# A change to a kernel

A Trainium2 kernel in raw Bass. Each change is traced through the code before it is run; then its result is given, and at the end why.

## The inputs

From the reference program:

~~~python
D_MODEL = 2048
BATCH = 1
SEQ = 256
DEPTH = 1
CHUNK = 64
N_MIXERS = 4
CONV_KERNEL = 31
LN_EPS = 1e-5
RWKV_HEAD_DIM = 64
RWKV_HEADS = D_MODEL // RWKV_HEAD_DIM
DECAY_LORA = 96
AAA_LORA = 96
GATE_LORA = 256
GN_EPS = 64e-5
SHORT_KERNEL = 3
FOX_HEAD_DIM = 128
FOX_HEADS = D_MODEL // FOX_HEAD_DIM
Q_BLOCK = 128
D_FF = 4 * D_MODEL
RMS_EPS = 1e-6
HEAD_DIM = 128
N_GDN_HEADS = 8
N_MOBA_HEADS = 8
GDN_WIDTH = N_GDN_HEADS * HEAD_DIM
MOBA_WIDTH = N_MOBA_HEADS * HEAD_DIM
MIX_WIDTH = GDN_WIDTH + MOBA_WIDTH
IN_PROJ_WIDTH = 4 * GDN_WIDTH + 2 * N_GDN_HEADS + 3 * MOBA_WIDTH
GDN_CONV = 4
GDN_CHUNK = 64
MOBA_BLOCK = 256
MOBA_TOPK = 3
MOBA_Q_CHUNK = 64
REL_BUCKETS = 32
REL_MAX_DIST = 128
MEM_LEN = 256
N_XATTN_HEADS = 4
XATTN_WIDTH = N_XATTN_HEADS * HEAD_DIM
D_FF_2 = 5632
FFN_CONV = 3
EPS = 1e-6
NEG = -1e30
_drawn_inputs = setup_inputs
def setup_inputs(seed=0):
    out = dict(first_inputs(seed))
    for name, value in second_inputs(seed + 1).items():
        if name != "x":
            out[name + "_2"] = value
    return out
def setup_inputs(seed=0):
    import zlib
    import numpy as np
    out = dict(_drawn_inputs(seed))
    spreads = {}
    factors = {'norm1_g': 3.925,
     'norm2_g': 2.963,
     'cc_b_in': 3.185,
     'cc_ln_g': 3.297,
     'cc_ln_b': 3.362,
     'mix_norm_g_2': 3.254,
     'gdn_norm_g_2': 8.0,
     'moba_norm_g_2': 4.376,
     'xattn_norm_g_2': 8.0,
     'mem_norm_g_2': 8.0,
     'ffn_norm_g_2': 12.363,
     'ffn_conv_b_2': 18.167,
     'final_norm_g_2': 7.895}
    for name, (base, spread) in spreads.items():
        noise = np.random.default_rng([zlib.crc32(name.encode()), seed]).standard_normal(out[name].shape)
        drawn = base * np.exp(spread * noise) if base else spread * noise
        out[name] = __import__('jax').numpy.asarray(drawn.astype(out[name].dtype))
    for name, factor in factors.items():
        out[name] = (out[name] * factor).astype(out[name].dtype)
    return out
~~~

## The kernel

This version passes the check below. Parts that the changes do not touch are left out, as marked.

~~~python
from contextlib import ExitStack
import numpy as np
import concourse.bass as bass
from concourse import mybir
F32 = mybir.dt.float32
F32R = mybir.dt.float32r
ALU = mybir.AluOpType
ACT = mybir.ActivationFunctionType
AX = mybir.AxisListType
P = 128
T = 256
TT = T // P
# ... lines 13 to 18 left out
SLOT_K = 2
# ... lines 20 to 29 left out
CHUNK = 64
NCH = T // CHUNK
# ... lines 32 to 45 left out
MASKS = ["identity", "ones", "cumsum", "same_chunk", "causal_neg", "merge1"] + [f"merge{n}_t" for n in range(1, 7)]
BIAS_W = 384
def masks():
    i, j = np.arange(P)[:, None], np.arange(P)[None, :]
    same = (i // CHUNK) == (j // CHUNK)
    out = {
        "identity": i == j,
        "ones": np.ones((P, P), bool),
        "cumsum": same & (i <= j),
        "same_chunk": same,
# ... lines 56 to 75 left out
    at, n = {}, 0
    for name, tiles in VECTORS:
        at[name] = n
        n += tiles
    for name, tiles, taps in FILTERS:
        at[name] = n
# ... lines 82 to 84 left out
class Signal:
    def __init__(self, handle, step=1):
        self.handle, self.step, self.count, self.values, self.rehearsing = handle, step, 0, {}, True
    def mark(self, *key):
        self.count += self.step
        if key:
            self.values[key] = self.count
        return self.handle, self.step
    def note(self, *key):
        self.values[key] = self.count
    def at(self, *key):
        if self.rehearsing:
            return self.handle, self.values.get(key, 1)
        return self.handle, self.values[key]
# ... lines 99 to 106 left out
        before = self.holder.get(i)
        self.holder[i], self.place[key] = key, i
        return self.buffers[i], self.given.get(before, [])
    def at(self, *key):
        return self.buffers[self.place.get(key, 0)]
    def give(self, key, *signals):
        self.given[key] = [s.last() for s in signals]
class Threads:
# ... lines 115 to 118 left out
    def step(self):
# ... lines 120 to 122 left out
    def finish(self):
        while self.live:
            self.step()
# ... lines 126 to 161 left out
WIDE_K = SLOT_K * COLS // PAIR
class Kernel:
    def __init__(self, nc, stack, dram):
        self.nc, self.stack, self.dram = nc, stack, dram
        self.signals = []
        self.pe_done, self.act_done, self.dve_done, self.pool_done = (
            self.new_signal(n) for n in ("pe_done", "act_done", "dve_done", "pool_done"))
# ... lines 169 to 171 left out
        self.landed = {n: self.new_signal(f"{n}_landed", 16) for n in (
            "masks", "columns", "more masks", "filters", "one_hot", "bias_neg", "rel_bias", "w_ba", "heads", "bias")}
# ... lines 174 to 176 left out
        self.rings = [self.acc, self.bank, self.sq, self.tmp, self.gate, self.glu, self.ffn_pad, self.ffn_gate] = [
            Ring(b) for b in (self.acc_buf, self.bank_buf, self.sq_buf, self.tmp_buf, self.gate_buf, self.glu_buf,
                              self.ffn_pad_buf, self.ffn_gate_buf)]
        self.rewind()
    def new_signal(self, name, step=1):
        self.signals.append(Signal(self.stack.enter_context(self.nc.semaphore(name)), step))
# ... lines 183 to 189 left out
    def m(self, name):
        return self.mask[:, MASKS.index(name), :]
    def buffers(self):
# ... lines 193 to 206 left out
        rows = self.sbuf("rows", [P, 2, T])
        self.row = {norm: rows[:, i % 2, :] for i, norm in enumerate(NORMS)}
# ... lines 209 to 213 left out
        self.bank_buf = [self.psum(f"small{i}", [P, 512]) for i in range(4)]
# ... lines 215 to 229 left out
        self.inputs = [self.sbuf(f"heads{g}", [P, 4, CT, T]) for g in range(2)]
# ... lines 231 to 254 left out
        self.decay, self.a, self.a_t, self.u_t, self.qk_t = ([self.work[:, n, t] for t in range(TT)] for n in range(5))
        flat = lambda n: self.work[:, n].rearrange("p t h n -> p (t h n)")
        self.qk_squares = [flat(n).rearrange("p (h t) -> p h t", h=CT) for n in (1, 2)]
        off = self.sq_buf[0].rearrange("p k t -> p (k t)").rearrange("p (t h n) -> p t h n", t=TT, h=CT)
        self.off = [off[:, t] for t in range(TT)]
# ... lines 260 to 282 left out
    def plan(self):
# ... lines 284 to 291 left out
        def wide(key, name, col, k0=0, n=D, in_turn=False):
            steps, rows = [], range(k0, k0 + n, WIDE_K * P)
            for s, half in [(s, half) for s in range(len(rows)) for half in range(2)] if in_turn else [
                    (s, half) for half in range(2) for s in range(len(rows))]:
                steps.append((half, s, len(self.parts)))
                c = col + half * PAIR
                self.parts.append([d[name][rows[s]:rows[s] + WIDE_K * P, c:c + PAIR].rearrange("(k p) n -> p k n", p=P)])
                self.on_pool.append(False)
            self.order[key] = [(half, s, i, s == len(rows) - 1) for half, s, i in steps]
# ... lines 301 to 307 left out
        product(("keys",), "w_xkv_2", 0, 0)
# ... lines 309 to 345 left out
def by_head(bank):
    return bank.rearrange("p (h n) -> p h n", h=CT)
def four(mask):
    return mask.unsqueeze(1).broadcast_to([P, CT, P])
def cut(t):
    return slice(t * P, (t + 1) * P)
# ... lines 352 to 368 left out
def dve_lo(k, dve, i):
# ... lines 370 to 372 left out
    dve.tensor_tensor(k.w_lo[i % SPLIT], k.w_raw[i % RAW], k.w_hi[i % SPLIT].bitcast(F32), ALU.subtract).then_inc(
        *k.dve_done.mark("w_lo", i))
def pool_lo(k, pool, i):
# ... lines 376 to 378 left out
    pool.tensor_tensor(k.w_lo[i % SPLIT], k.w_raw[i % RAW], k.w_hi[i % SPLIT].bitcast(F32), ALU.subtract).then_inc(
        *k.pool_done.mark("w_lo", i))
def pe_product(k, pe, key, x, ready, tokens_out=False, k_tiles=range(KT), held=None, opening=True, closing=True,
# ... lines 382 to 384 left out
        psum, free = k.acc.take(held)
        for f in free:
            pe.wait_ge(*f)
    psum = k.acc.at(held)
    for s, i in enumerate(k.slots[key]):
        hi, lo = k.w_hi[i % SPLIT], k.w_lo[i % SPLIT]
        pe.wait_ge(*k.lo_done(i))
        for part in range(TT if tokens_out else CT):
            for kk in range(SLOT_K):
                n_k = s * SLOT_K + kk
                kt = k_tiles[n_k]
                if part == 0 and kt % every == 0:
                    for made in ready(kt // every):
                        pe.wait_ge(*made)
                if tokens_out:
                    out, t = psum[:, part * COLS:(part + 1) * COLS], cut(part)
                    triples = [(x.hi[:, kt, t], hi[:, kk, :]), (x.lo[:, kt, t], hi[:, kk, :]), (x.hi[:, kt, t], lo[:, kk, :])]
                    opens = True
                else:
                    out, n = psum[:, part * T:(part + 1) * T], cut(part)
                    triples = [(hi[:, kk, n], x.hi[:, kt, :]), (hi[:, kk, n], x.lo[:, kt, :]), (lo[:, kk, n], x.hi[:, kt, :])]
# ... lines 406 to 413 left out
        k.pe_beside.step()
def pe_plain_product(k, pe, key, x, ready, tokens_out=False):
    psum, free = k.acc.take(key)
    for f in free:
        pe.wait_ge(*f)
    for s, i in enumerate(k.slots[key]):
        w = k.w_raw[i % RAW]
        pe.wait_ge(*k.w_landed[i % RAW].at(i))
        for part in range(TT if tokens_out else CT):
            for kk in range(SLOT_K):
                kt = s * SLOT_K + kk
                if part == 0 and kt % CT == 0:
                    for made in ready(kt // CT):
                        pe.wait_ge(*made)
                first, final = kt == 0, kt == KT - 1
                if tokens_out:
                    done = pe.matmul(psum[:, part * COLS:(part + 1) * COLS], x[:, kt, cut(part)], w[:, kk, :], start=first,
                                     stop=final, skip_group_check=True)
                else:
                    done = pe.matmul(psum[:, part * T:(part + 1) * T], w[:, kk, cut(part)], x[:, kt, :],
# ... lines 434 to 437 left out
        k.pe_beside.step()
def pe_wide_product(k, pe, key, x, ready, k_tiles=range(KT), every=CT):
    for half, s, i, last in k.order[key]:
# ... lines 441 to 444 left out
        psum = k.acc.at(*key, half)
        hi, lo = k.w_hi_wide[i % SPLIT], k.w_lo_wide[i % SPLIT]
        pe.wait_ge(*k.lo_done(i))
        for part in range(PT):
            for kk in range(WIDE_K):
                kt = k_tiles[s * WIDE_K + kk]
                if part == 0 and kt % every == 0:
                    for made in ready(kt // every):
                        pe.wait_ge(*made)
                out, n = psum[:, part * 2 * T:(part + 1) * 2 * T], cut(part)
                pe.matmul(out, hi[:, kk, n], x.both[:, kt].rearrange("p a t -> p (a t)"), start=s == 0 and kk == 0, stop=False,
                          skip_group_check=True)
                done = pe.matmul(out[:, 0:T], lo[:, kk, n], x.hi[:, kt, :], start=False, stop=last and kk == WIDE_K - 1,
# ... lines 458 to 462 left out
        k.pe_beside.step()
def act_wide_product(k, act, key, evict=None):
    for half, s, i, last in k.order[key]:
# ... lines 466 to 468 left out
        k.act_beside.step()
def dve_wide_product(k, dve, key, evict=None):
    for half, s, i, last in k.order[key]:
# ... lines 472 to 474 left out
        k.dve_beside.step()
def pool_wide_product(k, pool, key):
    for half, s, i, last in k.order[key]:
        pool_lo(k, pool, i + SPLIT)
        k.pool_beside.step()
# ... lines 480 to 485 left out
def dve_second_row(k, dve, out, key, half):
    dve.wait_ge(*k.act_done.at("first row", *key, half))
    dve.tensor_tensor(out, out, two_rows(k.acc.at(*key, half))[1], ALU.add).then_inc(*k.dve_done.mark("rows added", *key, half))
# ... lines 489 to 500 left out
def act_product(k, act, key, evict=None):
    for i in k.slots[key]:
# ... lines 503 to 505 left out
        k.act_beside.step()
def dve_product(k, dve, key, evict=None):
    for i in k.slots[key]:
# ... lines 509 to 511 left out
        k.dve_beside.step()
def pool_product(k, pool, key):
    for i in k.slots[key]:
        pool_lo(k, pool, i + SPLIT)
        k.pool_beside.step()
# ... lines 517 to 519 left out
def dve_part(k, dve, x, g, n, src, name):
    hi = x.hi[:, g * CT:g * CT + n, :]
    dve.wait_ge(*k.act_done.at("hi", name, g))
    dve.tensor_tensor(x.lo[:, g * CT:g * CT + n, :], src, hi.bitcast(F32), ALU.subtract).then_inc(
# ... lines 524 to 527 left out
def dve_pair(k, dve, x, n, src, name):
    hi = x.hi[:, n * PT:(n + 1) * PT, :]
    dve.wait_ge(*k.act_done.at("hi", name, n))
    dve.tensor_tensor(x.lo[:, n * PT:(n + 1) * PT, :], src, hi.bitcast(F32), ALU.subtract).then_inc(*k.dve_done.mark("lo", name, n))
# ... lines 532 to 558 left out
def pe_total(k, pe, norm):
    bank, free = k.bank.take("total", norm)
# ... lines 561 to 563 left out
    pe.matmul(bank[:, 0:T], k.m("ones"), k.square_sum[0][:, 0:T], start=True, stop=True).then_inc(*k.pe_done.mark("total", norm))
# ... lines 565 to 577 left out
        done = dve.scalar_tensor_tensor(out=out[:, t, :], in0=src[:, t, :], scalar=k.col(gain, g * CT + t), in1=k.row[norm],
                                        op0=ALU.mult, op1=ALU.mult)
# ... lines 580 to 599 left out
def dve_residual(k, dve, key, b, acc, before, bias=None):
# ... lines 601 to 606 left out
        done = dve.tensor_tensor(x, x, y, ALU.add)
# ... lines 608 to 621 left out
        done = act.activation(x.hi[:, n, :], k.x[:, n, :], ACT.Copy, scale=gain_column(k, gain, n))
    done.then_inc(*k.act_done.mark("hi", norm, b, half))
    k.act_done.note("hi", norm, b)
def dve_prepare(k, dve, norm, b, gain, x, half=None):
    dve.wait_ge(*k.act_done.at("hi", norm, b, half))
    for n in tiles_of(b, half):
        done = dve.scalar_tensor_tensor(out=x.lo[:, n, :], in0=k.x[:, n, :], scalar=gain_column(k, gain, n),
                                        in1=x.hi[:, n, :].bitcast(F32), op0=ALU.mult, op1=ALU.subtract)
# ... lines 630 to 647 left out
def sp_conformer(k, sp):
    d = k.dram
    def load_x(g):
        tiles = slice(g * CT, (g + 1) * CT)
# ... lines 652 to 660 left out
    for g in range(CT):
        sp_load(k, sp, RAW + g)
        tiles = slice(g * CT, (g + 1) * CT)
# ... lines 664 to 669 left out
def pe_sum_of_squares(k, pe, norm, n_before):
    yield from idle(n_before)
    bank, free = k.bank.take("total", norm)
# ... lines 673 to 676 left out
    pe.matmul(bank[:, 0:T], k.m("ones"), k.squares[:, 0, :], start=True, stop=True).then_inc(*k.pe_done.mark("total", norm))
# ... lines 678 to 688 left out
def pe_conformer(k, pe):
    k.pe_beside.start(pe_sum_of_squares(k, pe, "norm1", 4))
    def mem_column():
        yield from idle(26)
        bank, free = k.bank.take("mem column")
# ... lines 694 to 696 left out
        for t in range(TT):
            done = pe.transpose(bank[:, cut(t)], k.row["mem_norm"][:, cut(t)], k.m("identity"))
        done.then_inc(*k.pe_done.mark("mem column"))
        yield
    def bias_rows():
        yield from idle(30)
        bank, free = k.bank.take("bias rows")
# ... lines 704 to 708 left out
        pe.matmul(bank[0:NM, 0:BIAS_W], k.rel, k.hot, start=True, stop=True).then_inc(*k.pe_done.mark("bias rows"))
        yield
    def add_to_mean(b):
        bank = k.bank.at("mean")
        pe.wait_ge(*k.dve_done.at("u", b))
        for t in range(b * PT, (b + 1) * PT):
            done = pe.matmul(bank[:, 0:T], k.m("ones"), k.u[:, t, :], start=t == 0, stop=t == KT - 1)
# ... lines 716 to 731 left out
    def sums_of_layer_norm():
# ... lines 733 to 737 left out
        bank, free = k.bank.take("variance")
# ... lines 739 to 741 left out
        for t in range(PT):
            done = pe.matmul(bank[:, 0:T], k.m("ones"), k.squares[:, t, :], start=t == 0, stop=t == PT - 1)
        done.then_inc(*k.pe_done.mark("variance"))
        yield
    pe_plain_product(k, pe, ("keys",), k.mem_scaled, lambda g: [k.act_done.at("scaled", "mem_norm", g)])
# ... lines 747 to 751 left out
def act_conformer(k, act):
# ... lines 753 to 767 left out
    def square(norm, g, src):
        part = slice(g * CT, (g + 1) * CT)
# ... lines 770 to 802 left out
        psum = k.acc.at(("cc_in", b))
# ... lines 804 to 807 left out
    for b in range(D // PAIR):
# ... lines 809 to 811 left out
        if b == 5:
            act.wait_ge(*k.dve_done.at("bias rows"))
# ... lines 814 to 818 left out
    act_product(k, act, ("keys",))
# ... lines 820 to 830 left out
    for b in range(D // PAIR):
        part = slice(b * PT, (b + 1) * PT)
        act.wait_ge(*k.dve_done.at("centred", b))
        act.activation(k.squares[:, part, :], k.u[:, part, :], ACT.Square).then_inc(*k.act_done.mark("squares", "layer_norm", b))
    act.wait_ge(*k.pe_done.at("variance"))
    act.activation(k.row["layer_norm"], k.bank.at("variance")[:, 0:T], ACT.Sqrt, bias=k.eps[:, 1:2], scale=1.0 / D).then_inc(
        *k.act_done.mark("root", "layer_norm"))
    k.bank.give(("variance",), k.act_done)
    def silu(b):
        part = slice(b * PT, (b + 1) * PT)
        act.wait_ge(*k.dve_done.at("row applied", b))
        for n in range(b * PT, (b + 1) * PT):
            done = act.activation(k.u[:, n, :], k.u[:, n, :], ACT.Silu, scale=k.col("cc_ln_g", n), bias=k.col("cc_ln_b", n))
        done.then_inc(*k.act_done.mark("silu", b))
        act.wait_ge(*k.act_done.last())
        act.activation(k.conv_operand.hi[:, part, :], k.u[:, part, :], ACT.Copy).then_inc(*k.act_done.mark("hi", "conv_out", b))
    first = k.slots["cc_out", 0][0]
    silu(0)
    act_hi(k, act, first)
    silu(1)
    silu(2)
    act_hi(k, act, first + 1)
    silu(3)
    act_hi(k, act, first + 2)
    values()
    silu(4)
    act_hi(k, act, first + 3)
    for b in range(5, D // PAIR):
        silu(b)
    for b in range(CT):
        act_product(k, act, ("cc_out", b), lambda: act_next(k, act, "norm2", b, k.h, ("cc_in", D // PAIR - 1), ("cc_out", b),
                                                                    "norm2_g"))
def act_next(k, act, norm, b, x, target_free, key, gain=None):
    if x is not None:
# ... lines 865 to 870 stand in the diff
    dve_sum_of_squares(k, dve, "norm1")
    dve_row(k, dve, "norm1")
    dve.wait_ge(*k.dve_done.at("row", "norm1"))
    for g in range(CT):
        hg = k.normed[:, g * CT:(g + 1) * CT, :]
        dve.wait_ge(*k.pe_done.at("used", 2 * g + 1))
        dve.tensor_tensor(hg, hg, spread_row(k.row["norm1"], CT), ALU.mult).then_inc(*k.dve_done.mark("normed", g))
    def bias_rows():
        dve.wait_ge(*k.pe_done.at("bias rows"))
        dve.wait_ge(*k.landed["bias_neg"].at(0))
        dve.tensor_tensor(k.neg, k.neg, k.bank.at("bias rows")[0:NM, 0:BIAS_W], ALU.add).then_inc(*k.dve_done.mark("bias rows"))
        k.bank.give(("bias rows",), k.dve_done)
        yield
    def mem_squares():
        dve_sum_of_squares(k, dve, "mem_norm")
        yield
    def convolve(b):
        src = k.glu.at(b)
        dve.wait_ge(*k.dve_done.at("glu", b))
        for j in range(CONV_K):
            for t in range(PT):
                n = b * PT + t
                out, tap, w = k.u[:, n, :], src[:, t, j:j + T], k.col("cc_dw", n * CONV_K + j)
                if j == 0:
                    dve.tensor_scalar(out, tap, w, k.col("cc_dw_b", n), ALU.mult, ALU.add).then_inc(*k.dve_done.mark("tap", t, b, j))
                else:
                    dve.wait_ge(*k.dve_done.at("tap", t, b, j - 1))
                    dve.scalar_tensor_tensor(out=out, in0=tap, scalar=w, in1=out, op0=ALU.mult, op1=ALU.add).then_inc(
                        *k.dve_done.mark("tap", t, b, j))
            if j % 4 == 3:
# ... lines 901 to 904 left out
        psum = k.acc.at(("cc_in", 0))
# ... lines 906 to 948 left out
    def keys():
        dve.wait_ge(*k.pe_done.at("keys"))
        dve_times_row(k, dve, "mem_norm", k.mem_k, k.acc.at(("keys",)), "keys")
        k.acc.give((("keys",),), k.dve_done)
    for b in range(D // PAIR):
        dve_product(k, dve, ("cc_in", b), lambda: glu(b))
    dve_product(k, dve, ("keys",), keys)
# ... lines 956 to 962 left out
    for b in range(D // PAIR):
        ub = k.u[:, b * PT:(b + 1) * PT, :]
        dve.wait_ge(*k.act_done.at("mean"))
        dve.tensor_tensor(ub, ub, spread_row(k.mean, PT), ALU.subtract).then_inc(*k.dve_done.mark("centred", b))
# ... lines 967 to 975 left out
    def low(b):
        part = slice(b * PT, (b + 1) * PT)
        dve.wait_ge(*k.act_done.at("hi", "conv_out", b))
        hi = k.conv_operand.hi[:, part, :].bitcast(F32)
        dve.tensor_tensor(k.conv_operand.lo[:, part, :], k.u[:, part, :], hi, ALU.subtract).then_inc(
# ... lines 981 to 1002 left out
        before = [k.act_done.at("squares", "norm1", b), k.x_landed[b].at(0)]
# ... lines 1004 to 1060 left out
def dve_mlp(k, dve):
    def scale(c, b, half):
# ... lines 1063 to 1065 left out
        dve.wait_ge(*k.dve_done.at("rows added", "w1", c, b, half))
# ... lines 1067 to 1074 left out
        before = [k.dve_done.at("added", "w2", c - 1, b, half)] if c else [k.act_done.at("squares", "norm2", b)]
# ... lines 1076 to 1091 left out
def pe_two_norms(k, pe):
    bank, free = k.bank.take("total", "mix_norm")
    for f in free:
        pe.wait_ge(*f)
    for n, name in enumerate(("mix_norm", "final1")):
        pe.wait_ge(*k.dve_done.at("sums", name))
        done = pe.matmul(bank[:, n * T:(n + 1) * T], k.m("ones"), k.square_sum[n][:, 0:T], start=True, stop=True)
# ... lines 1099 to 1129 left out
def pe_gates(k, pe):
# ... lines 1131 to 1133 left out
    bank, free = k.bank.take("token column")
# ... lines 1135 to 1137 left out
    for t in range(TT):
        done = pe.transpose(bank[:, cut(t)], k.row["mix_norm"][:, cut(t)], k.m("identity"))
    done.then_inc(*k.pe_done.mark("token column"))
    yield
    bank, free = k.bank.take("b and a")
# ... lines 1143 to 1148 left out
    for kt in range(KT):
        wide = slice(kt * n, kt * n + P)
        for j, (w, x) in enumerate([(k.w_ba_hi, k.h.hi), (k.w_ba_hi, k.h.lo), (k.w_ba_lo, k.h.hi)]):
            done = pe.matmul(bank[:, 0:T], w[:, wide], x[:, kt, :], start=kt == 0 and j == 0, stop=kt == KT - 1 and j == 2)
# ... lines 1153 to 1155 left out
    bank, free = k.bank.take("b and a turned")
    for f in free:
        pe.wait_ge(*f)
    pe.wait_ge(*k.act_done.at("b and a rows"))
    for t in range(TT):
        done = pe.transpose(bank[:, t * n:(t + 1) * n], k.ba_rows[:, cut(t)], k.m("identity")[0:n, 0:n])
# ... lines 1162 to 1165 left out
    bank, free = k.bank.take("sums of g")
# ... lines 1167 to 1169 left out
    for t in range(TT):
        pe.matmul(bank[:, t * NG:(t + 1) * NG], k.m("cumsum"), k.g[:, t, :], start=True, stop=True)
        pe.matmul(bank[:, (TT + t) * NG:(TT + t + 1) * NG], k.m("same_chunk"), k.g[:, t, :], start=True, stop=True)
# ... lines 1173 to 1175 left out
    for odd, at in ((0, bank[:, NCH * NG:]), (1, ends)):
        r = half_of(odd)
        for t in range(TT):
            done = pe.matmul(at[:, t * NG:(t + 1) * NG], k.m("ones")[r], k.g[r, t, :], start=True, stop=True)
    done.then_inc(*k.pe_done.mark("sums of g"))
    yield
def act_gates(k, act):
# ... lines 1183 to 1185 left out
    act.wait_ge(*k.landed["heads"].at(0))
# ... lines 1187 to 1196 left out
    act.activation(k.ba_rows, k.bank.at("b and a")[0:n, 0:T], ACT.Copy).then_inc(*k.act_done.mark("b and a rows"))
# ... lines 1198 to 1214 left out
    act.activation(ab, ab, ACT.Ln, bias=k.m("ones")[:, 0:1]).then_inc(*k.act_done.mark("softplus log"))
# ... lines 1216 to 1227 left out
def dve_gates(k, dve):
    n = 2 * NG
    yield
    dve.wait_ge(*k.act_done.at("w_ba_hi"))
    dve.tensor_tensor(k.w_ba_lo[:, 0:KT * n], k.w_ba, k.w_ba_hi[:, 0:KT * n].bitcast(F32), ALU.subtract).then_inc(
        *k.dve_done.mark("w_ba_lo"))
    yield from idle(5)
    wide = lambda v: v.unsqueeze(1).broadcast_to([P, TT, NG])
    e, ab, sp = k.small[:, 0], k.small[:, 1], k.small[:, 2]
    dve.wait_ge(*k.act_done.at("b and a columns"))
    dve.wait_ge(*k.landed["heads"].at(0))
    dve.tensor_tensor(e, k.ba[:, :, NG:2 * NG], wide(k.dt_bias), ALU.add).then_inc(*k.dve_done.mark("a plus bias"))
    dve.wait_ge(*k.act_done.at("beta exp"))
    dve.tensor_scalar(k.beta, k.beta, 1.0, None, ALU.add).then_inc(*k.dve_done.mark())
    dve.wait_ge(*k.dve_done.last())
    dve.reciprocal(k.beta, k.beta).then_inc(*k.dve_done.mark("beta"))
    dve.wait_ge(*k.act_done.at("softplus log"))
    dve.scalar_tensor_tensor(out=sp, in0=e, scalar=0.0, in1=ab, op0=ALU.max, op1=ALU.add).then_inc(*k.dve_done.mark())
    dve.wait_ge(*k.act_done.at("a"))
    dve.wait_ge(*k.dve_done.last())
    dve.scalar_tensor_tensor(out=k.g, in0=sp, scalar=-1.0, in1=wide(k.a_log), op0=ALU.mult, op1=ALU.mult).then_inc(
        *k.dve_done.mark("g"))
    yield
    yield
    bank = k.bank.at("sums of g")
    upto = bank[:, 0:TT * NG].rearrange("p (t n) -> p t n", t=TT)
    whole = bank[:, TT * NG:2 * TT * NG].rearrange("p (t n) -> p t n", t=TT)
    dve.wait_ge(*k.pe_done.at("sums of g"))
    dve.tensor_copy(k.cum, upto).then_inc(*k.dve_done.mark("cum"))
    dve.wait_ge(*k.act_done.at("ends"))
    dve.wait_ge(*k.dve_done.last())
    dve.tensor_tensor(k.k_decay, whole, k.cum, ALU.subtract).then_inc(*k.dve_done.mark("k_decay log"))
# ... lines 1260 to 1270 stand in the diff
            pe.wait_ge(*f)
        return bank
    yield
    bank = open_bank("sums of squares", g)
    for n, name in enumerate("qk"):
        pe.wait_ge(*k.act_done.at("squares", name, g))
        for t in range(TT):
            for h in heads:
                i = (n * TT + t) * CT + h
                done = pe.matmul(bank[:, i:i + 1], k.qk_squares[n][:, h, cut(t)], k.m("ones")[:, 0:1], start=True, stop=True)
    done.then_inc(*k.pe_done.mark("sums of squares", g))
    yield
# ... lines 1283 to 1299 stand in the diff
        bank = open_bank("a turned", g, t)
        pe.wait_ge(*k.dve_done.at("a", g, t))
        for h in heads:
            done = pe.transpose(bank[:, cut(h)], k.a[t][:, h, :], k.m("identity"))
        done.then_inc(*k.pe_done.mark("a turned", g, t))
        bank = open_bank("qk turned", g, t)
        pe.wait_ge(*k.dve_done.at("qk", g, t))
        for h in heads:
            done = pe.transpose(bank[:, cut(h)], k.qk_t[t][:, h, :], k.m("identity"))
        done.then_inc(*k.pe_done.mark("qk turned", g, t))
        yield
    for t in range(TT):
        bank = open_bank("k turned", g, t)
        for h in heads:
            done = pe.transpose(bank[:, cut(h)], kt[:, h, cut(t)], k.m("identity"))
        done.then_inc(*k.pe_done.mark("k turned", g, t))
    yield
    for n in LEVELS:
        for t in range(TT):
# ... lines 1319 to 1326 stand in the diff
            u, y = k.u_t[t], k.decay[t]
            pe.wait_ge(*k.act_done.at("y", g, n, t))
# ... lines 1329 to 1340 stand in the diff
        bank = open_bank("v", g, t)
        pe.wait_ge(*k.dve_done.at("u", g, 6, t))
        pe.wait_ge(*k.act_done.at("v turned", g))
        for h in heads:
            done = pe.matmul(bank[:, cut(h)], k.u_t[t][:, h, :], vb[:, t, h, :], start=True, stop=True)
        done.then_inc(*k.pe_done.mark("v", g, t))
        bank = open_bank("w", g, t)
        pe.wait_ge(*k.act_done.at("kb", g, t))
        for h in heads:
            done = pe.matmul(bank[:, cut(h)], k.kb[:, t, h, :], k.u_t[t][:, h, :], start=True, stop=True)
        done.then_inc(*k.pe_done.mark("w", g, t))
    yield
    def from_state(c):
        t, r, tok = c // TT, half_of(c), slice(c * CHUNK, (c + 1) * CHUNK)
        bank = open_bank("carried", g, c)
        pe.wait_ge(*k.dve_done.at("state", g, c - 1))
        pe.wait_ge(*k.act_done.at("w", g, t))
        for h in heads:
            done = pe.matmul(bank[r, cut(h)], k.a_t[t][:, h, r], k.state[:, h, :], start=True, stop=True)
        done.then_inc(*k.pe_done.mark("carried", g, c))
        bank = k.bank.at("inter", g, t) if c == 3 else open_bank("inter", g, t)
        for h in heads:
            done = pe.matmul(bank[r, cut(h)], qt[:, h, tok], k.state[:, h, :], start=True, stop=True)
        done.then_inc(*k.pe_done.mark("inter", g, c))
    def grown(c):
        t, r = c // TT, half_of(c)
        bank = open_bank("grown", g, c)
        if c:
            pe.wait_ge(*k.dve_done.at("v new", g, c))
        else:
            pe.wait_ge(*k.act_done.at("v", g, t))
        pe.wait_ge(*k.dve_done.at("kd", g, t))
        for h in heads:
            done = pe.matmul(bank[:, cut(h)], k.kd[r, t, h, :], k.a[t][r, h, :], start=True, stop=True)
        done.then_inc(*k.pe_done.mark("grown", g, c))
    def intra(t):
        bank = open_bank("intra", g, t)
        pe.wait_ge(*k.dve_done.at("v new", g, 2 * t + 1))
        pe.wait_ge(*k.act_done.at("qk turned", g, t))
        for h in heads:
            done = pe.matmul(bank[:, cut(h)], k.qk_t[t][:, h, :], k.a[t][:, h, :], start=True, stop=True)
# ... lines 1382 to 1398 left out
def act_delta(k, act, g):
    heads = range(CT)
    hs = slice(g * CT, (g + 1) * CT)
# ... lines 1402 to 1408 left out
    for t in range(TT):
        for h in heads:
            c = g * CT + h
            act.activation(k.u_t[t][:, h, :], k.m("cumsum"), ACT.Copy, scale=k.g[:, t, c:c + 1]).then_inc(
                *k.act_done.mark("g by column", g, t))
    yield
    bank = k.bank.at("sums of squares", g)
# ... lines 1416 to 1423 left out
    for t in range(TT):
        d = k.decay[t]
        act.wait_ge(*k.dve_done.at("decay log", g, t))
        for h in heads:
# ... lines 1428 to 1432 left out
    for t in range(TT):
        act.wait_ge(*k.pe_done.at("a turned", g, t))
        act.activation(k.a_t[t], by_head(k.bank.at("a turned", g, t)), ACT.Copy).then_inc(*k.act_done.mark("a turned", g, t))
        k.bank.give(("a turned", g, t), k.act_done)
        act.wait_ge(*k.pe_done.at("qk turned", g, t))
        act.activation(k.qk_t[t], by_head(k.bank.at("qk turned", g, t)), ACT.Copy).then_inc(*k.act_done.mark("qk turned", g, t))
        k.bank.give(("qk turned", g, t), k.act_done)
        yield
    for t in range(TT):
        bank = k.bank.at("k turned", g, t)
        act.wait_ge(*k.pe_done.at("k turned", g, t))
        act.wait_ge(*k.dve_done.at("factors", g))
        for h in heads:
            c = g * CT + h
            act.activation(k.kb[:, t, h, :], bank[:, cut(h)], ACT.Copy, scale=k.beta_decay[:, t, c:c + 1]).then_inc(
                *k.act_done.mark("kb", g, t))
    yield
    for n in LEVELS:
        for t in range(TT):
# ... lines 1452 to 1454 left out
            else:
                act.wait_ge(*k.pe_done.at("u step", g, n - 1, t))
            act.activation(k.decay[t], by_head(k.bank.at("y", g, n, t)), ACT.Copy).then_inc(*k.act_done.mark("y", g, n, t))
# ... lines 1458 to 1460 left out
    for t in range(TT):
        act.wait_ge(*k.pe_done.at("v", g, t))
        act.activation(k.a[t], by_head(k.bank.at("v", g, t)), ACT.Copy).then_inc(*k.act_done.mark("v", g, t))
        k.bank.give(("v", g, t), k.act_done)
        act.wait_ge(*k.pe_done.at("w", g, t))
        act.activation(k.a_t[t], by_head(k.bank.at("w", g, t)), ACT.Copy).then_inc(*k.act_done.mark("w", g, t))
        k.bank.give(("w", g, t), k.act_done)
    yield
    def inter(t):
        bank, rows = k.bank.at("inter", g, t), slice(0, P) if t else slice(CHUNK, P)
        act.wait_ge(*k.pe_done.at("inter", g, 2 * t + 1))
        for h in heads:
            c = g * CT + h
            act.activation(k.o[g][rows, t, h, :], bank[rows, cut(h)], ACT.Copy, scale=k.grown[rows, t, c:c + 1]).then_inc(
# ... lines 1475 to 1485 left out
    for t in range(TT):
        act.wait_ge(*k.dve_done.at("o", g, t))
        for h in heads:
# ... lines 1489 to 1499 left out
def dve_delta(k, dve, g):
    heads = range(CT)
    hs = slice(g * CT, (g + 1) * CT)
# ... lines 1503 to 1513 left out
    for t in range(TT):
        dve.wait_ge(*k.act_done.at("g by column", g, t))
        for h in heads:
            c = g * CT + h
            u = k.u_t[t][:, h, :]
# ... lines 1519 to 1522 left out
    for t in range(TT):
        dve.wait_ge(*k.pe_done.at("rows", g, t))
        dve.tensor_tensor(k.decay[t], four(k.m("causal_neg")), by_head(k.bank.at("rows", g, t)), ALU.subtract).then_inc(
            *k.dve_done.mark("decay log", g, t))
        k.bank.give(("rows", g, t), k.dve_done)
    yield
    for t in range(TT):
        bank = k.bank.at("kk", g, t)
# ... lines 1531 to 1533 left out
        for h in heads:
            c = g * CT + h
            done = dve.scalar_tensor_tensor(out=k.a[t][:, h, :], in0=bank[:, cut(h)], scalar=k.beta_unit[:, t, c:c + 1],
# ... lines 1537 to 1540 left out
        dve.tensor_tensor(k.qk_t[t], by_head(k.bank.at("qk", g, t)), k.decay[t], ALU.mult).then_inc(*k.dve_done.mark("qk", g, t))
        k.bank.give(("qk", g, t), k.dve_done)
        yield
    yield
    yield
    for t in range(TT):
        a, at, u = k.a[t], k.a_t[t], k.u_t[t]
        dve.wait_ge(*k.act_done.at("a turned", g, t))
        for src, mask, out, name in ((at, "merge1_t", u, "u"), (a, "merge1", a, "inv")):
            dve.tensor_tensor(out, src, four(k.m(mask)), ALU.mult).then_inc(*k.dve_done.mark())
            dve.wait_ge(*k.dve_done.last())
            dve.scalar_tensor_tensor(out=out, in0=out, scalar=-1.0, in1=four(k.m("identity")), op0=ALU.mult, op1=ALU.add).then_inc(
                *k.dve_done.mark(name, g, 1, t))
    for t in range(TT):
        bank = k.bank.at("k turned", g, t)
        dve.wait_ge(*k.act_done.at("kb", g, t))
        for h in heads:
            c = g * CT + h
            done = dve.tensor_scalar(k.kd[:, t, h, :], bank[:, cut(h)], k.k_decay[:, t, c:c + 1], None, ALU.mult)
        done.then_inc(*k.dve_done.mark("kd", g, t))
        k.bank.give(("k turned", g, t), k.dve_done)
    yield
    for n in LEVELS:
        yield
        for t in range(TT):
            inv, u = k.a[t], k.u_t[t]
            if n < 6:
                dve.wait_ge(*k.pe_done.at("inv step", g, n, t))
                dve.wait_ge(*k.dve_done.at("inv", g, n - 1, t))
                dve.tensor_tensor(inv, inv, by_head(k.bank.at("inv step", g, n, t)), ALU.subtract).then_inc(
                    *k.dve_done.mark("inv", g, n, t))
# ... lines 1572 to 1578 stand in the diff
    state = k.state
    def v_new(c):
        t, r = c // TT, half_of(c)
        v = k.a[t]
        dve.wait_ge(*k.pe_done.at("carried", g, c))
        dve.wait_ge(*k.act_done.at("v", g, t))
        dve.tensor_tensor(v[r], v[r], by_head(k.bank.at("carried", g, c))[r], ALU.subtract).then_inc(*k.dve_done.mark("v new", g, c))
        k.bank.give(("carried", g, c), k.dve_done)
    def grow(c):
        t, bank = c // TT, k.bank.at("grown", g, c)
        dve.wait_ge(*k.pe_done.at("grown", g, c))
        if c == 0:
            dve.tensor_copy(state, by_head(bank)).then_inc(*k.dve_done.mark("state", g, c))
        else:
            dve.wait_ge(*k.pe_done.at("inter", g, c))
            for h in heads:
                done = dve.scalar_tensor_tensor(out=state[:, h, :], in0=state[:, h, :], scalar=k.ends[:, t, c % TT, g * CT + h:g * CT + h + 1],
                                                in1=bank[:, cut(h)], op0=ALU.mult, op1=ALU.add)
            done.then_inc(*k.dve_done.mark("state", g, c))
        k.bank.give(("grown", g, c), k.dve_done)
    def out(t):
        o, bank = k.o[g][:, t], by_head(k.bank.at("intra", g, t))
        dve.wait_ge(*k.pe_done.at("intra", g, t))
        dve.wait_ge(*k.act_done.at("inter", g, t))
        if t == 0:
            first, rest = slice(0, CHUNK), slice(CHUNK, P)
            dve.tensor_copy(o[first], bank[first]).then_inc(*k.dve_done.mark())
            dve.tensor_tensor(o[rest], o[rest], bank[rest], ALU.add).then_inc(*k.dve_done.mark("o", g, t))
        else:
# ... lines 1608 to 1635 left out
        done = dve.tensor_tensor(k.o[g][:, t], k.o[g][:, t], factor, ALU.mult)
# ... lines 1637 to 1639 left out
def pool_delta(k, pool, g):
    yield from idle(6)
    for n in LEVELS:
        for t in range(TT):
# ... lines 1644 to 1648 left out
            pool.tensor_tensor(k.off[t], k.a_t[t], four(k.m(f"merge{n}_t")), ALU.mult).then_inc(*k.pool_done.mark("off", g, n, t))
# ... lines 1650 to 1652 left out
def pe_turn(k, pe, name, g, src, ready):
    for half in range(2):
        bank, free = k.bank.take(name, g, half)
# ... lines 1656 to 1658 left out
        for n in range(CT):
            h, t = half * 2 + n // TT, n % TT
            done = pe.transpose(bank[:, cut(n)], src(t, h), k.m("identity"))
# ... lines 1662 to 1668 left out
def pe_moba(k, pe, h):
    g, own = h // CT, slice(h * HD, (h + 1) * HD)
    q, keys = k.mq[g][:, h % CT, :], k.mk[g][:, h % CT, :]
# ... lines 1672 to 1674 left out
        bank, free = k.bank.take(*key)
# ... lines 1676 to 1678 left out
    bank = open_bank("moba", "scores", h)
    pe.wait_ge(*k.dve_done.at("moba", g))
    pe.wait_ge(*k.dve_done.at("moba", 2 + g))
    for t in range(TT):
        done = pe.matmul(bank[:, t * P:t * P + (t + 1) * P], q[:, cut(t)], keys[:, 0:(t + 1) * P], start=True, stop=True)
# ... lines 1684 to 1687 left out
    bank = open_bank("moba", "turned", h)
    pe.wait_ge(*k.act_done.at("moba", "exp", h))
    for i, (t, n, at) in enumerate(blocks):
        done = pe.transpose(bank[:, cut(i)], e[:, at:at + P], k.m("identity"))
    done.then_inc(*k.pe_done.mark("moba", "turned", h))
    yield
    bank = open_bank("moba", "out", h)
    pe.wait_ge(*k.act_done.at("moba", "turned", h))
    pe.wait_ge(*k.act_done.at("moba", 4 + g))
    for i, (t, n, at) in enumerate(blocks):
        done = pe.matmul(bank[:, cut(t)], p_t[:, cut(i)], k.v_own[:, n, own], start=n == 0, stop=n == t)
    done.then_inc(*k.pe_done.mark("moba", "out", h))
    yield
def act_moba(k, act, h):
# ... lines 1702 to 1706 left out
    for t in range(TT):
        seg = slice(t * P, t * P + (t + 1) * P)
# ... lines 1709 to 1715 left out
    bank = k.bank.at("moba", "out", h)
    act.wait_ge(*k.pe_done.at("moba", "out", h))
    act.activation(k.mq[g][:, h % CT, :], bank[:, 0:T], ACT.Copy).then_inc(*k.act_done.mark())
    for t in range(TT):
        act.activation(e[:, cut(t)], bank[:, cut(t)], ACT.Square, accum_out=small[:, 2, t:t + 1]).then_inc(
# ... lines 1721 to 1723 left out
def dve_moba(k, dve, h):
# ... lines 1725 to 1732 left out
    for t in range(TT):
        seg = slice(t * P, t * P + (t + 1) * P)
# ... lines 1735 to 1746 left out
def pe_moba_norm(k, pe, g):
    yield
    pe_turn(k, pe, "moba norm", g, lambda t, h: k.mq[g][:, h, cut(t)], k.dve_done.at("moba normed", g))
# ... lines 1750 to 1760 left out
def dve_moba_norm(k, dve, g):
    hs = slice(g * CT, (g + 1) * CT)
# ... lines 1763 to 1769 left out
    rows = k.mq[g].rearrange("p h (t n) -> p (h t) n", t=TT)
    factor = root.rearrange("p h t -> p (h t)").unsqueeze(2).broadcast_to([P, CT * TT, HD])
    dve.tensor_tensor(rows, rows, factor, ALU.mult).then_inc(*k.dve_done.mark("moba normed", g))
# ... lines 1773 to 1775 left out
def in_turn(heads, depth):
    waiting, live = list(heads), []
# ... lines 1778 to 1800 left out
def pe_mixer(k, pe):
    def turn_v(g):
        yield from idle(TURN_AFTER - 1)
        for t in range(TT):
# ... lines 1805 to 1808 left out
            for h in range(CT):
                done = pe.transpose(bank[:, cut(h)], k.z[g][:, h, cut(t)], k.m("identity"))
# ... lines 1811 to 1837 left out
def act_mixer(k, act):
    d = k.dram
    def start():
# ... lines 1841 to 1844 left out
        act.dma_start(k.dt_bias, d["dt_bias"].partition_broadcast(P)).then_inc(*k.landed["heads"].mark(0))
        act.dma_start(k.a_log, d["a_log"].partition_broadcast(P)).then_inc(*k.landed["heads"].mark(0))
# ... lines 1847 to 1851 left out
    def turn_v(g):
        for t in range(TT):
            act.wait_ge(*k.pe_done.at("v turned", g, t))
            act.wait_ge(*k.dve_done.at("beta"))
            for h in range(CT):
                c = g * CT + h
                act.activation(k.v_beta[g][:, t, h, :], k.bank.at("v turned", g, t)[:, cut(h)], ACT.Copy,
# ... lines 1859 to 1862 left out
        psum = k.acc.at(("w_in", 3, g))
# ... lines 1864 to 1870 left out
        psum, half = k.acc.at(("moba", b)), k.v_own[:, :, (b - 4) * COLS:(b - 3) * COLS]
# ... lines 1872 to 1988 left out
def pe_cross(k, pe):
    def open_bank(*key):
        bank, free = k.bank.take(*key)
# ... lines 1992 to 1994 left out
    def scores(h):
        bank = open_bank("cross", "scores", h)
        pe.wait_ge(*k.dve_done.at("cross q", h))
        for t in range(TT):
            done = pe.matmul(bank[:, t * T:(t + 1) * T], k.cross_q[:, h, cut(t)], k.mem_k[:, h, :], start=True, stop=True)
        done.then_inc(*k.pe_done.mark("cross", "scores", h))
    def turned(h):
        bank = open_bank("cross", "turned", h)
        pe.wait_ge(*k.dve_done.at("cross", "shares", h))
        for n in range(TT):
            for t in range(TT):
                i, at = n * TT + t, t * T + n * P
                done = pe.transpose(bank[:, cut(i)], k.cross_e[h][:, at:at + P], k.m("identity"))
        done.then_inc(*k.pe_done.mark("cross", "turned", h))
    def out(h):
        bank = open_bank("cross", "out", h)
# ... lines 2011 to 2016 left out
    def first_heads():
# ... lines 2018 to 2021 left out
        bank = open_bank("cross column")
        pe.wait_ge(*k.dve_done.at("row", "xattn_norm"))
        for t in range(TT):
            done = pe.transpose(bank[:, cut(t)], k.row["xattn_norm"][:, cut(t)], k.m("identity"))
# ... lines 2026 to 2043 left out
def act_cross(k, act):
    def first_row(h):
        psum = k.acc.at("xq", h // 2)
        act.wait_ge(*k.pe_done.at("xq", h // 2))
        act.activation(k.cross_q[:, h, :], two_rows(psum)[0][:, h % 2, :], ACT.Copy).then_inc(*k.act_done.mark("xq first row", h))
    def exponentials(h):
# ... lines 2050 to 2052 left out
        for t in range(TT):
            seg = slice(t * T, (t + 1) * T)
# ... lines 2055 to 2094 left out
def dve_cross(k, dve):
    def second_row(h):
        q, psum = k.cross_q[:, h, :], k.acc.at("xq", h // 2)
# ... lines 2098 to 2112 left out
    def shares(h):
# ... lines 2114 to 2117 left out
        for t in range(TT):
            seg = slice(t * T, (t + 1) * T)
            dve.tensor_scalar(e[:, seg], e[:, seg], inv[:, t:t + 1], None, ALU.mult).then_inc(*k.dve_done.mark("cross", "shares", h))
    def low(h):
        hi = k.mid.hi[:, h, :]
        dve.wait_ge(*k.act_done.at("hi", "cross_out", h))
        dve.tensor_tensor(k.mid.lo[:, h, :], k.bank.at("cross", "out", h)[:, 0:T], hi.bitcast(F32), ALU.subtract).then_inc(
# ... lines 2125 to 2204 left out
def dve_ffn(k, dve):
# ... lines 2206 to 2224 left out
    def padded(c, half):
# ... lines 2226 to 2228 left out
        dve.wait_ge(*k.dve_done.at("rows added", "gate", c, half))
# ... lines 2230 to 2232 left out
    def hidden(c, half):
# ... lines 2234 to 2237 left out
        dve.wait_ge(*k.dve_done.at("rows added", "up", c, half))
# ... lines 2239 to 2247 left out
        before = [k.dve_done.at("added", "ffn_down", p - 1, b, half)] if p else [k.act_done.at("squares", "ffn_norm", b)]
# ... lines 2249 to 2278 left out
def sp_store(k, sp):
    for g in range(CT):
        tiles = slice(g * CT, (g + 1) * CT)
# ... lines 2282 to 2362 left out
~~~

## The check

Each version is built for the chip and then run in the instruction-level simulator with its race detector on. The run must end, and the outputs must be finite and agree with the reference within bounds. A version can fail by a data race, a semaphore race, a deadlock, NaN or inf, wrong values, a read of memory that it has not written, or a refusal by the build. The simulator fills memory that was never written with NaN and refuses most reads of bytes that still belong to an earlier tile. The race detector takes semaphore waits and drains, with what follows from them, as order. Queue order serves between TensorE's matmuls and transposes, except in the row-tile case below; on another engine it does not order a compute instruction's write after an earlier compute instruction's read, whatever the distance. It also counts as data races, when nothing orders them, two engines on one PSUM bank and 32-partition quadrant, reads included; two matmuls from different row tiles of one tiling mode into one bank and quadrant; and two Pool instructions in which different Q7 cores both read or both write the same 16 partitions, the cores being counted from each operand's start partition. A wait on an engine's compute instruction covers its earlier compute instructions. Most reads of SBUF or PSUM bytes last written under another tensor's name are refused, padding included.

## Change 1, to the kernel above

~~~diff
--- before.py
+++ after.py
@@ -865,6 +865,9 @@
         act_prepare(k, act, norm, b, x, target_free, k.dve_done.at("added", *key), gain)
     k.act_beside.start(after(1, act_squares_of_x(k, act, norm, b, k.dve_done.at("added", *key))))
 def dve_conformer(k, dve):
+    for bank in k.bank_buf:
+        dve.memset(bank, 0.0).then_inc(*k.dve_done.mark("banks cleared"))
+    k.bank.give(None, k.dve_done)
     dve.wait_ge(*k.landed["columns"].at(0))
     dve.tensor_tensor(k.double_gain, k.col("final_g", 0, KT), k.col("mix_norm_g_2", 0, KT), ALU.mult).then_inc(
         *k.dve_done.mark("double gain"))
@@ -1260,11 +1263,13 @@
     k.bank.give(("sums of g",), k.dve_done)
     yield
 LEVELS = range(2, 7)
+HALVES = [slice(0, CHUNK), slice(CHUNK, P)]
 def half_of(c):
     return slice((c % TT) * CHUNK, (c % TT + 1) * CHUNK)
 def pe_delta(k, pe, g):
     qt, kt, vb = k.q_t[g], k.k_t[g], k.v_beta[g]
     heads = range(CT)
+    in_halves = [(h, r) for h in heads for r in HALVES]
     def open_bank(*key):
         bank, free = k.bank.take(*key)
         for f in free:
@@ -1283,17 +1288,19 @@
     for t in range(TT):
         bank = open_bank("rows", g, t)
         pe.wait_ge(*k.dve_done.at("logs by column", g, t))
-        pe.matmul(bank, k.m("same_chunk"), k.u_t[t].rearrange("p h n -> p (h n)"), start=True, stop=True).then_inc(
-            *k.pe_done.mark("rows", g, t))
+        for r in HALVES:
+            done = pe.matmul(by_head(bank)[r, :, r], k.m("ones")[r, 0:CHUNK], k.u_t[t][r, :, r], start=True, stop=True)
+        done.then_inc(*k.pe_done.mark("rows", g, t))
     yield
     for t in range(TT):
         bank = open_bank("kk", g, t)
-        for h in heads:
-            done = pe.matmul(bank[:, cut(h)], kt[:, h, cut(t)], kt[:, h, cut(t)], start=True, stop=True)
+        for h, r in in_halves:
+            keys = kt[:, h, cut(t)][:, r]
+            done = pe.matmul(by_head(bank)[r, h, r], keys, keys, start=True, stop=True)
         done.then_inc(*k.pe_done.mark("kk", g, t))
         bank = open_bank("qk", g, t)
-        for h in heads:
-            done = pe.matmul(bank[:, cut(h)], qt[:, h, cut(t)], kt[:, h, cut(t)], start=True, stop=True)
+        for h, r in in_halves:
+            done = pe.matmul(by_head(bank)[r, h, r], qt[:, h, cut(t)][:, r], kt[:, h, cut(t)][:, r], start=True, stop=True)
         done.then_inc(*k.pe_done.mark("qk", g, t))
         yield
     for t in range(TT):
@@ -1319,8 +1326,8 @@
             bank = open_bank("y", g, n, t)
             pe.wait_ge(*k.pool_done.at("off", g, n, t))
             pe.wait_ge(*k.dve_done.at("inv", g, n - 1, t))
-            for h in heads:
-                done = pe.matmul(bank[:, cut(h)], k.off[t][:, h, :], k.a[t][:, h, :], start=True, stop=True)
+            for h, r in in_halves:
+                done = pe.matmul(by_head(bank)[r, h, r], k.off[t][r, h, r], k.a[t][r, h, r], start=True, stop=True)
             done.then_inc(*k.pe_done.mark("y", g, n, t))
         yield
         for t in range(TT):
@@ -1329,12 +1336,12 @@
             pe.wait_ge(*k.dve_done.at("u", g, n - 1, t))
             if n < 6:
                 bank = open_bank("inv step", g, n, t)
-                for h in heads:
-                    done = pe.matmul(bank[:, cut(h)], u[:, h, :], y[:, h, :], start=True, stop=True)
+                for h, r in in_halves:
+                    done = pe.matmul(by_head(bank)[r, h, r], u[r, h, r], y[r, h, r], start=True, stop=True)
                 done.then_inc(*k.pe_done.mark("inv step", g, n, t))
             bank = open_bank("u step", g, n, t)
-            for h in heads:
-                done = pe.matmul(bank[:, cut(h)], y[:, h, :], u[:, h, :], start=True, stop=True)
+            for h, r in in_halves:
+                done = pe.matmul(by_head(bank)[r, h, r], y[r, h, r], u[r, h, r], start=True, stop=True)
             done.then_inc(*k.pe_done.mark("u step", g, n, t))
         yield
     for t in range(TT):
@@ -1572,7 +1579,9 @@
                 k.bank.give(("inv step", g, n, t), k.dve_done)
             dve.wait_ge(*k.pe_done.at("u step", g, n, t))
             dve.wait_ge(*k.dve_done.at("u", g, n - 1, t))
-            dve.tensor_tensor(u, u, by_head(k.bank.at("u step", g, n, t)), ALU.subtract).then_inc(*k.dve_done.mark("u", g, n, t))
+            for r in HALVES:
+                dve.tensor_tensor(u[r, :, r], u[r, :, r], by_head(k.bank.at("u step", g, n, t))[r, :, r], ALU.subtract).then_inc(
+                    *k.dve_done.mark("u", g, n, t))
             k.bank.give(("u step", g, n, t), k.dve_done)
         yield
     yield
~~~

### Trace

1. The hunks, in order.
- `dve_conformer`: four `dve.memset(bank, 0.0)` over `k.bank_buf` (four PSUM tiles [128, 512] f32), four increments of `dve_done`, then `k.bank.give(None, k.dve_done)`.
- `HALVES` = partitions or columns 0:64 and 64:128; `in_halves` = eight (h, r) pairs.
- "rows": two matmuls, K=64, M=64, N=4x64, in place of one full matmul.
- "kk" and "qk": eight matmuls each, K=128, M=64, N=64, diagonal blocks only.
- "y": eight matmuls, K=64, M=64, N=64, on `k.off` and `k.a`.
- "inv step" and "u step": the same shape, on `u_t` and `decay`.
- `dve_delta`: the `u` update becomes two instructions over diagonal blocks, with two marks under one key.

2. Do the memsets race with the first matmul in each bank? `Ring.take` does `before = self.holder.get(i)` and returns `self.given.get(before, [])`. The first take of each of the four banks has `before` = None, so it now receives `given[None]`, which is `s.last()` of `dve_done` after the fourth memset, count 4. The takers print `for f in free: pe.wait_ge(*f)` wherever their lines are shown; several early takers have that part left out. PE precedes none of its bank writes to that wait in the shown cases, and a wait for 4 covers the three earlier memsets. The memsets are DVE's first instructions and have no wait in front, so PE cannot wait in a circle. Later takes see a real holder and are unchanged.

3. Is `given[None]` present when PE is emitted? `Signal.at` has a `rehearsing` branch, so a first pass collects values that engines emitted later produce. The lines of `rewind` are left out. Ordinary takes on PE depend on gives made by ACT and DVE in the same way, and the new key travels by that same dictionary. `k.acc` has its own `given`, so the acc ring gets no stray wait.

4. Is the memset legal? VectorE writes PSUM with a 4-byte dtype, and each bank is 2 KiB, all of one tile. The Trainium skill (PSUM page) says such a write neither sets nor clears written-bits; all new matmuls use `start=True`, so they overwrite regardless.

5. "rows" values. The old product at output row m, column n was the sum of `u[i, n]` over i in m's chunk. For r = 0:64 the new one contracts `ones[0:64, 0:64]` with `u_t[0:64, :, 0:64]`, giving the same sum in the diagonal block; r = 64:128 gives the other block. Output [64, 4, 64] has the same shape as the moving operand, 256 columns, inside one bank. Partition starts 0 and 64 are legal tile positions, row 64 with column 64 for the second.

6. Do the two halves collide as row tiles in one bank and quadrant? Row tile 0-63 writes partitions 0-63, quadrants 0 and 1. Row tile 64-127 writes 64-127, quadrants 2 and 3. No quadrant is shared. The same holds for "y", "inv step" and "u step". In "kk" and "qk" K is the full 128, so there is one row position and only the column position changes. Consecutive h in the same r share the row tile, so queue order serves. Against the bank's previous matmuls, PE has waited for the consumer that waited for them.

7. Completion: `done.then_inc` sits on the last matmul, (h=3, r=64:128). Does it cover the r=0:64 matmuls, which are another row tile? The Trainium skill (TensorE page) states that matmuls start and complete in program order, and that one increment on the last tile is sound. The check's own rule also lets a wait cover earlier instructions of the engine.

8. What lies in the unwritten off-diagonal blocks? For "rows", `dve.tensor_tensor(k.decay[t], four(causal_neg), by_head(bank), subtract)` reads the whole bank. The off-diagonal bytes hold an older product in the same tile, or the memset's zero, so they are written, finite, and under the same tensor name. The mask's value is left out, but "intra" contracts `qk_t` over all 128 rows, so `causal_neg` must already kill cross-chunk entries after the exponential. A stale finite value shifts only a strongly negative exponent; the result would stay 0 unless the residue is more negative than the mask, which no shown producer suggests.

9. "kk" off-diagonal: `scalar_tensor_tensor` multiplies the bank by `beta_unit` and, on the cut lines, presumably `decay`. Stale finite times 0 is 0. "qk" is `bank * k.decay[t]`, again 0. Without the memset, a block never written would give NaN times 0; the memset is what closes that. So `a` and `qk_t` are block diagonal, and their transposes `a_t` and the turned `qk_t` are too.

10. Levels, n=2. `act.activation(k.decay[t], by_head(bank y), Copy)` copies the whole bank, so `decay` holds residue off the diagonal. PE reads only `y[r, h, r]`. Good. `dve.tensor_tensor(inv, inv, by_head(inv step), subtract)` is still whole-width: does residue in `k.a` off the diagonal reach a result? Its readers within levels are the "y" matmuls, now `k.a[t][r, h, r]`, and the same subtraction. At n=3, 4, 5 the residue accumulates by at most one finite bank value each time. At n=6 `if n < 6` skips it. After that `act.activation(k.a[t], ... "v")` overwrites all [128, 4, 128], before "intra", "grown" and `v_new` read it. The residue dies there.

11. `u_t` is different: "v" and "w" contract it at full width, `k.u_t[t][:, h, :]`. Its start is `at * merge1_t`, then `* -1 + identity`, with zero off the diagonal blocks. The new update touches only `u[r, :, r]` for both r, so zeros survive all of n=2..6. This is the one place where residue would have changed values, and the narrowed update prevents it.

12. Are the dropped blocks ever non-zero in the old arithmetic? `off` is `a_t` times merge masks; at n=6 blocks of 32 merge to 64, never across chunks. `a` and `u` were block diagonal, so y, inv and u products are exact on the two blocks.

13. Ordering of the `u` update: the waits for "u step" and the earlier "u" stand in front of both instructions. The two touch partitions 0-63 and 64-127, disjoint. `mark("u", g, n, t)` leaves the second count as the value, so PE at n+1 and "v" after n=6 wait for both. `k.bank.give` follows the second, so the next bank holder waits for both PSUM reads. All operands start at the same partition in each instruction.

14. Operand shapes: `kt[:, h, cut(t)][:, r]` is [128, 64]; `by_head(bank)[r, h, r]` is [64, 64]; stationary and moving both start at r's partition. Of the new matmuls, only "rows" has three-dimensional operands; the Trainium skill gives 4-D patterns for operands, and step and count fit.

15. Weighing. No shown line leaves an unordered access or a non-finite byte. The riskiest new access is the whole-bank read of unwritten off-diagonal blocks, closed by the memsets with `given[None]`, by `decay` being zero there, and by `u[r, :, r]`. Remaining doubt lies in the left-out mask value, ring rewind and the 3-D matmul operand. The forecast is a pass.

Verdict before the run: it passes the check (chance of passing: 82 in 100).

### Result

The version passed the check. It also gave the right result on a Trainium2 chip.

## Why change 1 passed

A near version read memory that it had not written, or went out of bounds:

~~~text
RuntimeError: Attempt to read data for psum tensor small2 (id: 5) accessed memory that's partially uninitialized
~~~

From that version to this one:

~~~diff
--- before.py
+++ after.py
@@ -866,4 +866,7 @@
     k.act_beside.start(after(1, act_squares_of_x(k, act, norm, b, k.dve_done.at("added", *key))))
 def dve_conformer(k, dve):
+    for bank in k.bank_buf:
+        dve.memset(bank, 0.0).then_inc(*k.dve_done.mark("banks cleared"))
+    k.bank.give(None, k.dve_done)
     dve.wait_ge(*k.landed["columns"].at(0))
     dve.tensor_tensor(k.double_gain, k.col("final_g", 0, KT), k.col("mix_norm_g_2", 0, KT), ALU.mult).then_inc(
~~~

The risk is the part of each bank that the new matmuls no longer write. "rows", "kk", "qk", "y" and the steps write only `by_head(bank)[r, ..., r]`, yet several consumers still read the whole bank: `four(k.m("causal_neg")), by_head(k.bank.at("rows", g, t))` and the `ACT.Copy` of "y" among them.

The near version differs only by lacking the four memsets and `k.bank.give(None, k.dve_done)`. It stopped with `psum tensor small2` "partially uninitialized". The message names no instruction; likely it is such a whole-bank read. The deciding rule is the message's: in the simulator, most reads of bytes never written are refused. `dve.memset(bank, 0.0)` writes every byte of the four banks in `k.bank_buf`, and the give under None supplies a first taker with the `dve_done` count to wait for.

Defined bytes are not yet right values. `u` is later contracted whole in "v" and "w", so its update is narrowed to `u[r, :, r]`, which keeps the zeros of the masked start. `k.a` does collect residue, but the level matmuls read `k.a[t][r, h, r]`, and the "v" copy overwrites it before "intra" or "grown". In "qk" the residue must meet a zero `decay`; what "kk" leaves in `a` must be cleared by its left-out factor or by the mask "merge1_t" before it reaches `u`. The lines making these are left out.

The two row tiles write different quadrants, and the check counts a race between row tiles only within one bank and quadrant. The passing kernel before the change wrote all 512 columns on all 128 partitions in these products, which protected the same reads.

The trace in hindsight. The forecast was right. Steps 2 and 9 decided it: step 9 names the memset as what stands between the whole-bank reads and never-written bytes, and step 2 orders it before the first takers. Step 11 rightly adds the narrowed `u` update.

Step 14 is false in "stationary and moving both start at r's partition": in "kk" and "qk" both operands span all 128 partitions from 0, as step 6 had it. Step 9 expected "NaN times 0" without the memset; the near version was stopped at the read itself.

Steps 3, 8, 9 and 12 lean on left-out lines: `rewind`, the value of `causal_neg`, the second factor of "kk", and the merge masks. The pass settles these doubts for the simulated run, and the chip run gave the right result too.

To carry over. When matmuls are narrowed to diagonal blocks while a consumer still reads the whole PSUM bank, check who first writes the other blocks, and follow their stale values to the last full-width contraction.
